# A change to a kernel

A Trainium2 kernel in Tile. Each change is traced through the code before it is run; then its result is given, and at the end why.

## The inputs

From the reference program:

~~~python
D_MODEL = 1024
BATCH = 1
SEQ = 256
DEPTH = 2
DEC_BATCH = 1
DEC_SEQ = 1024
PAST_LEN = 256
GRID_W = 64
EPS = 1e-6
H_A = 8
Q_LORA = 256
KV_LORA = 128
NOPE = 64
ROPE = 32
V_A = 64
D_A = H_A * V_A
ROPE_FREQ = ROPE // 4
ROPE_THETA = 10000.0
Q_BLOCK = 128
H_B = 4
DK_B = 128
DV_B = 128
D_B = H_B * DV_B
CONV_K = 3
CHUNK = 64
D_MIX = D_A + D_B
IN_SIZES = (Q_LORA, KV_LORA, ROPE, D_A, H_B * DK_B, H_B * DK_B, H_B * DV_B, D_B, 2 * H_B, 2 * H_B)
IN_DIM = Q_LORA + KV_LORA + ROPE + D_A + 2 * H_B * DK_B + H_B * DV_B + D_B + 4 * H_B
kernel_name = "hybrid_mla_gdn_diffusion_step"
F32 = jnp.float32
_drawn_inputs = setup_inputs
def setup_inputs(seed: int = 0) -> dict:
    key = jax.random.key(seed)
    ks = jax.random.split(key, 24)
    nrm = lambda k, shape, s: jax.random.normal(k, shape, F32) * s
    dt = jnp.exp(jax.random.uniform(ks[20], (DEPTH, 2, H_B), F32, np.log(1e-3), np.log(1e-1)))
    return {
        "x_prompt": nrm(ks[0], (BATCH, SEQ, D_MODEL), 1.0),
        "x_sample": nrm(ks[1], (DEC_BATCH, DEC_SEQ, D_MODEL), 1.0),
        "cache_ckv": nrm(ks[2], (DEC_BATCH, DEPTH, PAST_LEN, KV_LORA), 1.0),
        "cache_kpe": nrm(ks[3], (DEC_BATCH, DEPTH, PAST_LEN, ROPE), 1.0),
        "state_gdn": nrm(ks[4], (DEC_BATCH, DEPTH, 2, H_B, DK_B, DV_B), 0.1),
        "c": nrm(ks[5], (DEC_BATCH, D_MODEL), 1.0),
        "c_ctx": nrm(ks[6], (D_MODEL,), 1.0),
        "norm_w": 1.0 + nrm(ks[7], (DEPTH, D_MODEL), 0.02),
        "w_ada": nrm(ks[8], (DEPTH, D_MODEL, 3 * D_MODEL), D_MODEL ** -0.5),
        "b_ada": nrm(ks[9], (DEPTH, 3 * D_MODEL), 0.02),
        "w_in": nrm(ks[10], (DEPTH, D_MODEL, IN_DIM), D_MODEL ** -0.5),
        "q_a_norm": 1.0 + nrm(ks[11], (DEPTH, Q_LORA), 0.02),
        "w_qb": nrm(ks[12], (DEPTH, Q_LORA, H_A * (NOPE + ROPE)), Q_LORA ** -0.5),
        "kv_a_norm": 1.0 + nrm(ks[13], (DEPTH, KV_LORA), 0.02),
        "w_kvb": nrm(ks[14], (DEPTH, KV_LORA, H_A * (NOPE + V_A)), KV_LORA ** -0.5),
        "conv_w": nrm(ks[15], (DEPTH, CONV_K, 3 * H_B * DK_B), CONV_K ** -0.5),
        "a_log": jnp.log(jax.random.uniform(ks[16], (DEPTH, 2, H_B), F32, 1.0, 16.0)),
        "dt_bias": dt + jnp.log(-jnp.expm1(-dt)),
        "o_norm": 1.0 + nrm(ks[17], (DEPTH, DV_B), 0.02),
        "w_out": nrm(ks[18], (DEPTH, D_MIX, D_MODEL), D_MIX ** -0.5),
        "final_norm": 1.0 + nrm(ks[19], (D_MODEL,), 0.02),
    }
def setup_inputs(seed=0):
    import zlib
    import numpy as np
    out = dict(_drawn_inputs(seed))
    spreads = {}
    factors = {'cache_ckv': 4.987,
     'cache_kpe': 8.0,
     'q_a_norm': 8.0,
     'o_norm': 6.249,
     'final_norm': 2.829}
    for name, (base, spread) in spreads.items():
        noise = np.random.default_rng([zlib.crc32(name.encode()), seed]).standard_normal(out[name].shape)
        drawn = base * np.exp(spread * noise) if base else spread * noise
        out[name] = __import__('jax').numpy.asarray(drawn.astype(out[name].dtype))
    for name, factor in factors.items():
        out[name] = (out[name] * factor).astype(out[name].dtype)
    return out
~~~

## The kernel

This version passes the check below. Parts that the changes do not touch are left out, as marked.

~~~python
from collections import deque
from contextlib import ExitStack
import numpy as np
import concourse.bass as bass
from concourse import mybir
F32 = mybir.dt.float32
F32R = mybir.dt.float32r
AF = mybir.ActivationFunctionType
ALU = mybir.AluOpType
AX = mybir.AxisListType
PSUM = bass.MemoryType.PSUM
DRAM = bass.MemoryType.DRAM
P = 128
DM = 1024
KD = DM // P
SEQ = 256
NS = 1024
T = SEQ + NS
NT = T // P
PAST = 256
NK = T + PAST
DEPTH = 2
HA = 8
HB = 4
GW = 64
EPS = 1e-6
SCALE = 96.0 ** -0.5
BLK = ((0, 256), (256, 512), (768, 512))
TP = T + 2
NEG = -1e30
def coff(c):
    return c * P + (2 if c >= 2 else 0)
class Thread:
    def __init__(self, prio, gen, t):
        self.prio, self.gen, self.t = prio, gen, t
        self.q, self.wait = deque(), None
class Sched:
    LAT = {"PE": 190, "S": 200, "V": 180, "G": 150, "D": 900}
# ... lines 39 to 41 left out
    def __init__(self):
        self.th = []
        self.flags = set()
        self.t = 0.0
    def add(self, prio, gen):
        Sched.push(lambda: self.th.append(Thread(prio, gen, self.t)))
    def flag(self, name):
        Sched.push(lambda: self.flags.add(name))
    @staticmethod
    def push(f):
        if Sched.active is None:
            f()
        else:
            Sched.active.q.append(f)
    def run(self):
        while self.th:
            best = None
            for t in self.th:
                if t.q:
                    op = t.q[0]
# ... lines 62 to 68 left out
                if best is None or (r, t.prio) < best[:2]:
                    best = (r, t.prio, t)
            assert best, [(t.gen.__name__, t.wait) for t in self.th]
            r, _, t = best
            if t.q:
# ... lines 74 to 84 left out
            Sched.active = None
            self.th = [x for x in self.th if x.q or x.wait != "end"]
            if t.wait == "end" and t.q:
                t.gen, t.wait = iter(()), None
    @staticmethod
    def step(t):
        op = t.q.popleft()
        if isinstance(op, Op):
            op.emit()
        else:
            op()
    @staticmethod
    def span(x):
        if x.name not in Sched.wr:
            Sched.wr[x.name], Sched.rd[x.name] = [0.0] * 65, [0.0] * 65
        if x.space == PSUM:
# ... lines 101 to 109 left out
class Op:
    def __init__(self, call, eng, ns, outs, ins):
        self.call, self.eng, self.ns = call, eng, ns
        self.outs, self.ins = [Sched.span(x) for x in outs], [Sched.span(x) for x in ins]
        self.thread = Sched.active
        for n, _, _ in self.outs + self.ins:
            Sched.pending.setdefault(n, []).append(self)
    def start(self):
        s = Sched.clk.get(self.eng, 0.0)
        for n, a, b in self.ins:
            s = max(s, max(Sched.wr[n][a:b]))
        for n, a, b in self.outs:
            s = max(s, max(Sched.rd[n][a:b]))
            if self.eng != "PE":
                s = max(s, max(Sched.wr[n][a:b]))
            p = Sched.pred.get(n)
            if isinstance(p, float):
                s = max(s, p)
            elif p is not None:
                s = max(s, max(Sched.wr[p]), max(Sched.rd[p]))
        return s
    def emit(self):
        s = self.start()
        e = s + self.ns
        d = Sched.LAT[self.eng]
        Sched.clk[self.eng] = s + 450 if self.eng == "D" else e
        for n, a, b in self.ins:
            r = Sched.rd[n]
# ... lines 138 to 145 left out
class Eng:
    def __init__(self, eng, key):
        self.eng, self.key = eng, key
    def __getattr__(self, name):
        f = getattr(self.eng, name)
        def g(*a, **k):
            aps = [x for x in list(a[1:]) + list(k.values()) if hasattr(x, "start_partition")]
            acc = k.get("accum_out")
            outs = [a[0]] if acc is None else [a[0], acc]
            op = Op(lambda: f(*a, **k), self.key, self.ns(name, a, k, aps), outs, [x for x in aps if x is not acc])
            if Sched.active is None:
                op.emit()
            else:
                Sched.active.q.append(op)
        return g
# ... lines 161 to 186 left out
class Pool:
    def __init__(self, pool, bufs):
        self.pool, self.bufs, self.t0 = pool, bufs, Sched.clk.get("PE", 0.0)
    def tile(self, shape, dtype, tag=None, name=None, bufs=None):
        k = dict(name=name)
        p = self.t0
        if tag is not None:
            k["tag"] = tag
            h = Sched.hist.setdefault((id(self), tag), [])
            b = bufs or self.bufs
            if len(h) >= b:
                p = h[-b]
                while Sched.pending.get(p):
                    Sched.step(Sched.pending[p][0].thread)
        if bufs is not None:
            k["bufs"] = bufs
        t = self.pool.tile(shape, dtype, **k)
        Sched.span(t)
        Sched.pred[t.name] = p
        if tag is not None:
            h.append(t.name)
        return t
def body(tc, I, O):
# ... lines 210 to 214 left out
    def open_pool(stack, name, bufs=1, **k):
        return Pool(stack.enter_context(tc.tile_pool(name=name, bufs=bufs, **k)), bufs)
    PE, V, S, G, SY = Eng(nc.tensor, "PE"), Eng(nc.vector, "V"), Eng(nc.scalar, "S"), Eng(nc.gpsimd, "G"), Eng(nc.sync, "D")
    GD = Eng(nc.gpsimd, "D")
# ... lines 219 to 221 left out
    def bank(name):
        yield "bank"
        Sched.banks.remove(min(Sched.banks))
        t = pp.pool.tile([P, 512], F32, tag="mm", name=name)
        Sched.span(t)
        return t
    def free(t):
        Sched.push(lambda: Sched.banks.append(max(Sched.wr[t.name][0], Sched.rd[t.name][0])))
    def const(name, shape):
        t = cp.tile(shape, F32, name=name)
        SY.dma_start(t, I[name])
        return t
# ... lines 234 to 239 left out
    ones = cp.tile([P, 1], F32, name="ones")
    V.memset(ones, 1.0)
    twos = cp.tile([P, 64], F32, name="twos")
    V.memset(twos, 2.0)
    pw = cp.tile([P, 2], F32, name="pw")
    V.memset(pw[:, 0:1], -0.5)
    V.memset(pw[:, 1:2], 0.5)
    epsb = cp.tile([P, 1], F32, name="epsb")
    V.memset(epsb, EPS)
    adt = cp.tile([P, DEPTH, 2, 8], F32, name="adt")
    SY.dma_start(adt.rearrange("p a b c -> p (a b c)"), I["adt"].to_broadcast([P, DEPTH * 16]))
    sc = cp.tile([P, KD, 2], F32, name="sc")
    S.activation(sc, cvec.rearrange("p c k -> p k c"), AF.Silu)
    cwh = cp.tile([P, DEPTH, 12, 3], F32, name="cwh")
    V.tensor_scalar(cwh.rearrange("p a b c -> p (a b c)"), cwl.rearrange("p a b c -> p (a b c)"), 0.5, None, op0=ALU.mult)
    neg_ea = cp.tile([P, DEPTH, 8], F32, name="neg_ea")
    S.activation(neg_ea, adt[:, :, 0, :], AF.Exp)
    V.tensor_scalar(neg_ea, neg_ea, -1.0, None, op0=ALU.mult)
    onw = cp.tile([P, DEPTH, 1], F32, name="onw")
    V.tensor_scalar(onw, vecs[:, :, 11:12], 0.5, None, op0=ALU.mult)
    bada = const("bada", [P, DEPTH, 3, KD])
    modG = cp.tile([P, DEPTH, KD, 2], F32, name="modG")
    modA = cp.tile([P, DEPTH, KD, 2], F32, name="modA")
    modB = cp.tile([P, DEPTH, KD, 2], F32, name="modB")
    xs = dp.tile([T, DM], F32, name="xs")
    gates_d = dp.tile([8, P, T], F32, name="gates_d")
    qn_d = dp.tile([P, 2, T], F32, name="qn_d")
    ckv_d = dp.tile([P, T], F32, name="ckv_d")
    kpe_d = dp.tile([32, T], F32, name="kpe_d")
    o_d = dp.tile([8, P, T], F32, name="o_d")
    gate_d = dp.tile([DEPTH, 2, DM], F32, name="gate_d")
    def rsqrt_act(out, in_, scale=1.0, bias=0.0):
        S.activation(out, in_, AF.Ln, scale=scale, bias=bias)
        S.activation(out, out, AF.Exp, scale=-0.5)
    def ada(l, s, load, msb):
        for half in range(2):
            c0 = s * DM + half * 512
            pt = None
            for k in range(KD):
                w = load()
                SY.dma_start(w, I["w_ada"][l, k * P : (k + 1) * P, c0 : c0 + 512])
                yield 0
                if pt is None:
                    pt = yield from bank("adap")
                for j in range(4):
                    PE.matmul(pt[32 * j : 32 * j + 2, :P], sc[:, k, :], w[:, j * P : (j + 1) * P], start=(k == 0), stop=(k == KD - 1))
                yield 0
            for j in range(4):
                (V.tensor_copy if j % 2 else S.copy)(msb[32 * j : 32 * j + 2, :], pt[32 * j : 32 * j + 2, :P])
            free(pt)
            yield 0
            pt = yield from bank("modtp")
            PE.transpose(pt[:, 0:P], msb, ident)
            yield 0
            tp = pt[:, 0:P].rearrange("p (j x) -> p j x", x=32)[:, :, 0:2]
            ks = slice(half * 4, half * 4 + 4)
            mod = (modB, modA, modG)[s][:, l, ks]
            V.tensor_tensor(mod, tp, bada[:, l, s, ks].unsqueeze(2).to_broadcast([P, 4, 2]), op=ALU.add)
            free(pt)
            if s == 1:
                V.scalar_tensor_tensor(mod, in0=mod, scalar=1.0, in1=vecs[:, l, ks].unsqueeze(2).to_broadcast([P, 4, 2]), op0=ALU.add, op1=ALU.mult)
        if s == 2:
            for c in range(2):
                SY.dma_start(gate_d[l, c].rearrange("(k p) -> p k", p=P), modG[:, l, :, c])
    def norm_x(x, pool):
        junk = pool.tile([P, DM], mybir.dt.bfloat16, tag="junk", name="junk")
        ss = pool.tile([P, 1], F32, tag="ss", name="ss", bufs=4)
        S.activation(junk, x, AF.Square, accum_out=ss)
        rs = pool.tile([P, 1], F32, tag="rs", name="rs", bufs=4)
        V.tensor_scalar(ss, ss, 1.0 / DM, EPS, op0=ALU.mult, op1=ALU.add)
        G.tensor_tensor(rs, ss, pw[:, 0:1], op=ALU.pow)
        return rs
    def emit_h(l, t, x, hh, hl, pool):
# ... lines 313 to 316 left out
        xn = x if l == 0 else pool.tile([P, DM], F32, tag="xn", name="xn", bufs=1)
        V.tensor_scalar(xn, x, rs, None, op0=ALU.mult)
        yield 0
        for k0 in (0, 4):
# ... lines 321 to 325 left out
            hf = pool.tile([P, 4, P], F32, tag="hf", name="hf", bufs=2)
# ... lines 327 to 337 left out
    def alloc_h(hp):
        hh = [hp.tile([P, KD, n], F32R, name=f"hh{i}", tag=f"hh{i}") for i, (_, n) in enumerate(BLK)]
        hl = [hp.tile([P, KD, n], F32R, name=f"hl{i}", tag=f"hl{i}") for i, (_, n) in enumerate(BLK)]
        return hh, hl
    def mixer(l, hhl, hs):
        sd = Sched()
# ... lines 344 to 346 left out
        kqv_d = [dp.tile([3, P, TP], F32, name=f"kqv_d{l}_{h}") for h in range(HB)]
        ap = wd2 = bp = None
        fl = lambda t: t.rearrange("p a b c -> p (a b c)")
        thg = lambda: wp.tile([P, 512], F32, tag="thg", name="thg", bufs=2)
        st = lambda nm, sh=(P, 2, NT, HB): ap.tile(list(sh), F32, tag=nm, name=nm, bufs=1)
# ... lines 352 to 363 left out
        def open_gdn():
            nonlocal ap, wd2
            ap = open_pool(gs, f"a{l}", bufs=1)
            wd2 = [ap.tile([P, NT, P], F32, tag=f"wd{i}", name=f"wd{i}", bufs=1) for i in range(2)]
            for t in wd2:
                G.memset(t, 0.0)
            sd.flag("gdn")
        def init_thread():
# ... lines 372 to 374 left out
            for t in range(NT):
                x = ip.tile([P, DM], F32, tag="x", name="x", bufs=10)
                GD.dma_start(x, I["x"][t * P : (t + 1) * P, :])
                xt.append(x)
            msb = ip.tile([P, P], F32, tag="msb", name="msb", bufs=1)
            V.memset(msb, 0.0)
            for s in range(2):
                yield from ada(0, s, lambda: ip.tile([P, 512], F32, tag="wada", name="wada", bufs=14), msb)
# ... lines 383 to 386 left out
        def load_w(nm):
            M = 80 if nm == "misc" else P
            w = []
            for k0 in (0, 4):
                raw = wp.tile([P, 4, M], F32, tag="wr", name="wr", bufs=2)
                SY.dma_start(raw, srcs[nm][:, k0 : k0 + 4, :])
                hi = wp.tile([P, 4, M], F32R, tag="wh", name="wh", bufs=3)
                lo = wp.tile([P, 4, M], F32R, tag="wl", name="wl", bufs=3)
                w.append((raw, hi, lo))
            wtiles[nm] = w
        def split_w(nm, half):
            raw, hi, lo = wtiles[nm][half]
            V.tensor_copy(hi, raw)
            G.tensor_tensor(lo, raw, hi.bitcast(F32), op=ALU.subtract)
        st_ = {}
        def evac_misc(b, c0, n, ps):
            if b == 0:
                st_["zm"] = wp.tile([80, T], F32, tag="z", name="zm", bufs=2)
            S.copy(st_["zm"][:, c0 : c0 + n], ps[:80, :n])
            if b == 2:
                sd.flag("misc")
        def evac_conv(j, h, b, c0, n, ps):
            if b == 0:
                zp = wp.tile([P, T + 4], F32, tag="z", name="zp_sb", bufs=2)
# ... lines 411 to 419 left out
            y = wp.tile([P, 520], F32, tag="yc", name="yc", bufs=2)[:, : e - a]
# ... lines 421 to 423 left out
            th = wp.tile([P, 520], F32, tag="thc", name="thc", bufs=1)
# ... lines 425 to 429 left out
        def evac_gate(i, b, c0, n, ps):
            th = thg()
            S.activation(th[:, :n], ps[:, :n], AF.Tanh, scale=0.5)
            V.scalar_tensor_tensor(th[:, :n], in0=th[:, :n], scalar=1.0, in1=ps[:, :n], op0=ALU.add, op1=ALU.mult)
            SY.dma_start(gates_d[i, :, c0 : c0 + n], th[:, :n])
            if b == 2:
                sd.flag(f"gate{i}")
        def evac_lat(nm, b, c0, n, ps):
            if b == 0:
                lraw[nm] = wp.tile([P, T], F32, tag="z", name=nm, bufs=2)
            S.copy(lraw[nm][:, c0 : c0 + n], ps[:, :n])
            if nm != "l0":
                sd.add(1, lat_fin(nm, b, c0, n))
        def lat_fin(nm, b, c0, n):
# ... lines 444 to 455 left out
            rc = wp.tile([P, 4], F32, tag="rc", name="rc", bufs=2)
# ... lines 457 to 468 left out
            if b == 2:
# ... lines 470 to 473 left out
                else:
# ... lines 475 to 481 left out
                    for c in range(2):
                        SY.dma_start(O["new_ckv"][0, l, c * P : (c + 1) * P, :], sb[:, c * P : (c + 1) * P])
                    sd.flag("latk")
        evacs = {"misc": evac_misc}
        for nm in ("l0", "l1", "lk"):
            evacs[nm] = lambda b, c0, n, ps, nm=nm: evac_lat(nm, b, c0, n, ps)
        for h in range(HB):
# ... lines 489 to 493 left out
        def e_thread():
            for i in range(3 * 24):
                yield f"ev{i}"
                cur, b, c0, n, ps = evq[i]
                evacs[cur](b, c0, n, ps)
                free(ps)
                yield 0
            sd.flag("evac")
        def ada_thread():
            yield "gdn"
            load = lambda: wp.tile([P, 512], F32, tag="wa", name="wa", bufs=1)
            msb = wp.tile([P, P], F32, tag="msb", name="msb", bufs=1)
            G.memset(msb, 0.0)
            for ll, s in ((0, 2), (1, 0), (1, 1), (1, 2)):
                yield from ada(ll, s, load, msb)
            sd.flag("ada")
        def w_thread():
            order = ["misc", "k0", "q0", "v0", "gb0", "l0", "l1", "ga0", "ga1", "lk", "ga2", "ga3", "k1", "q1", "v1", "gb1", "k2", "q2", "v2", "gb2", "k3", "q3", "v3", "gb3"]
            need = {"q0": "misc2", "lk": "latq", "k1": "latk"}
            load_w(order[0])
            split_w(order[0], 0)
            split_w(order[0], 1)
            yield "gdn"
            for qi, cur in enumerate(order):
                nxt = order[qi + 1] if qi + 1 < len(order) else None
                if cur in need:
                    yield need[cur]
                M = 80 if cur == "misc" else P
                for b, (c0, n) in enumerate(BLK):
                    if b == 1 and nxt:
                        load_w(nxt)
                    if b == 2 and nxt:
                        split_w(nxt, 0)
                    ps = yield from bank("zp")
                    w = wtiles[cur]
                    for k in range(KD):
                        _, hi, lo = w[k // 4]
                        for i, (a, hx) in enumerate(((hi, hh), (hi, hl), (lo, hh))):
                            PE.matmul(ps[:M, :n], a[:, k % 4, :], hx[b][:, k, :], start=(k == 0 and i == 0), stop=(k == KD - 1 and i == 2))
                        yield 0
                    evq.append((cur, b, c0, n, ps))
                    sd.flag(f"ev{len(evq)-1}")
                if nxt:
                    split_w(nxt, 1)
            yield "evac"
            yield "latk"
            if l == 0:
                yield "ada"
            yield from open_attn()
        def s_thread():
# ... lines 544 to 546 left out
            kro = ap.tile([32, T], F32, tag="vtok", name="kro", bufs=1)
            kt2 = ap.tile([64, NS], F32, tag="oT", name="kt2", bufs=1)
            tab = ap.tile([64, NS], F32, tag="ktok", name="tab", bufs=1)
            SY.dma_start(tab, I["tab"][0:64, :])
            mtok = ap.tile([P, NT, 80], F32, tag="AI1", name="mtok", bufs=1)
# ... lines 552 to 569 left out
            t3 = ap.tile([P, 3, 80], F32, tag="AI0", name="t3", bufs=1)
# ... lines 571 to 606 left out
            grow = ap.tile([80, P], F32, tag="dm", name="grow", bufs=4)
            V.tensor_copy(grow, pr[:80, :P])
            free(pr)
            grow_d = dp.tile([2, NT, HB, P], F32, name=f"grow_d{l}")
# ... lines 611 to 613 left out
        def g_thread(h):
# ... lines 615 to 619 left out
            kq = ap.tile([P, 2, TP], F32, tag="kq", name="kq", bufs=1)
# ... lines 621 to 624 left out
            ktok = ap.tile([P, NT, P], F32, tag="ktok", name="ktok", bufs=1)
            vtok = ap.tile([P, NT, P], F32, tag="vtok", name="vtok", bufs=1)
            k2 = ap.tile([P, NT], F32, tag="k2", name="k2", bufs=2)
            for c0, m in groups:
# ... lines 629 to 635 left out
                for i in range(m):
                    jk = ap.tile([P, P], F32, tag="jk", name="jk", bufs=2)
                    S.activation(jk, ktok[:, c0 + i, :], AF.Square, accum_out=k2[:, c0 + i : c0 + i + 1])
            yield 0
            n2 = ap.tile([P, NT], F32, tag="n2", name="n2", bufs=2)
            V.tensor_scalar(n2, k2, EPS, None, op0=ALU.add)
            nn = ap.tile([P, NT], F32, tag="nn", name="nn", bufs=2)
            G.tensor_tensor(nn, n2, pw[:, 1:2].to_broadcast([P, NT]), op=ALU.pow)
            V.reciprocal(n2, n2)
            bp = ap.tile([P, 2, NT], F32, tag="bp", name="bp", bufs=2)
# ... lines 646 to 649 left out
            AI = [ap.tile([P, NT, 2, P], F32, tag=f"AI{d}", name=f"AI{d}", bufs=1) for d in range(2)]
            TT = [AI[d][:, :, 0, :] for d in range(2)]
            glx = ap.tile([P, 2, NT], F32, tag="glx", name="glx", bufs=2)
            def load_rb(c):
                t = ap.tile([P, 2, 2, P], F32, tag="g2", name="rb", bufs=2)
                for d in range(2):
                    SY.dma_start(t[:, d], grow_d[d, c : c + 2, h, :].unsqueeze(0).to_broadcast([P, 2, P]))
                return t
            diag_d = dp.tile([2, 4, 32, NT, 32], F32, name=f"diag_d{l}_{h}")
# ... lines 659 to 661 left out
            for c in range(NT + 1):
                if c < NT:
# ... lines 664 to 674 left out
                    for d in range(2):
                        dm = ap.tile([P, P], F32, tag="dm", name="dm", bufs=4)
# ... lines 677 to 686 left out
            for d in range(2):
                cd = ap.tile([P, NT, 32], F32, tag="cd", name="cd", bufs=2)
# ... lines 689 to 693 left out
            braw = ap.tile([104, 32, 32], F32, tag="bk0", name="braw", bufs=1)
            blk = ap.tile([104, 32, 32], F32, tag="bk1", name="blk", bufs=1)
# ... lines 696 to 701 left out
            vt = ap.tile([P, TP], F32, tag="oT", name="vt", bufs=1)
# ... lines 703 to 712 left out
            yield 0
            S.copy(blk[64:104], braw[64:104].rearrange("p a b -> p b a"))
            W = ap.tile([104, 32, 32], F32, tag="bk0", name="W", bufs=1)
            G.memset(W, 0.0)
            G.memset(W.rearrange("p a b -> p (a b)")[:, 0:1024:33], 1.0)
            yield 0
            for j in range(31):
                n = 31 - j
                tmp = ap.tile([104, 256], F32, tag="wtmp", name="wtmp", bufs=1)
# ... lines 722 to 726 left out
            WP = ap.tile([104, 32, 32], F32, tag="bk1", name="WP", bufs=1)
            S.copy(WP, W.rearrange("p a b -> p b a"))
            w_d = dp.tile([2, 2, NT, 4, 32, 32], F32, name=f"w_d{l}_{h}")
            for d in range(2):
                for q, src in ((d, W), (1 - d, WP)):
                    SY.dma_start(w_d[d, q].rearrange("c b j i -> (c b) j i"), src[64 * d : 64 * d + 40])
            kdb = ap.tile([P, 2, NT], F32, tag="kdb", name="kdb", bufs=2)
# ... lines 734 to 738 left out
            q2 = ap.tile([P, NT], F32, tag="q2", name="q2", bufs=2)
            for c0, m in groups:
# ... lines 741 to 745 left out
                for i in range(m):
                    jk = ap.tile([P, P], F32, tag="jk", name="jk2", bufs=2)
                    S.activation(jk, pt[:, i, :], AF.Square, accum_out=q2[:, c0 + i : c0 + i + 1])
                free(bk)
            V.tensor_scalar(q2, q2, EPS, 128.0 * EPS, op0=ALU.add, op1=ALU.mult)
            for d in range(2):
                for b in range(4):
                    bs_ = slice(32 * b, 32 * b + 32)
                    SY.dma_start(wd2[d][bs_, :, bs_], w_d[d, 0, :, b].rearrange("c j i -> j c i"))
            yield 0
            Hs = [ap.tile([P, NT, P], F32, tag=f"bk{d}", name="H", bufs=1) for d in range(2)]
            for c0, m in groups:
                for d in range(2):
                    bk = yield from bank("ph")
                    ph = b4(bk)
                    for i in range(m):
                        PE.matmul(ph[:, i, :], AI[d][:, c0 + i, 0, :], wd2[d][:, c0 + i, :])
                    (S.copy if d else V.tensor_copy)(Hs[d][:, c0 : c0 + m], ph[:, :m])
                    free(bk)
                    yield 0
            for d in range(2):
                for b in range(4):
                    bs_ = slice(32 * b, 32 * b + 32)
                    SY.dma_start(TT[d][bs_, :, bs_], w_d[d, 1, :, b].rearrange("c j i -> j c i"))
            yield 0
            for step in range(3):
                for c0, m in groups:
# ... lines 773 to 776 left out
                    for d in range(2):
                        if d == 0:
                            j = 2 - step
                            k0, k1, i0, i1 = (96, 128, 96, 128) if step == 0 else (64, 128, 64, 128) if step == 1 else (0, 128, 32, 128)
                        else:
                            j = 1 + step
                            k0, k1, i0, i1 = (0, 32, 0, 32) if step == 0 else (0, 64, 0, 64) if step == 1 else (0, 128, 0, 96)
                        for i in range(m):
                            PE.matmul(px[32 * j : 32 * j + 32, i, i0:i1], Hs[d][k0:k1, c0 + i, 32 * j : 32 * j + 32], TT[d][k0:k1, c0 + i, i0:i1])
                        ev.append((j, i0, i1))
                    for d, (j, i0, i1) in enumerate(ev):
                        dst, src = TT[d][32 * j : 32 * j + 32, c0 : c0 + m, i0:i1], px[32 * j : 32 * j + 32, :m, i0:i1]
                        if d == 0:
                            V.tensor_scalar(dst, src, -1.0, None, op0=ALU.mult)
                        else:
                            S.mul(dst, src, -1.0)
                    free(bk)
            yield 0
            oT = ap.tile([P, NT, P], F32, tag="oT", name="oT", bufs=1)
# ... lines 796 to 798 left out
            for ci, (d, cs, samp) in enumerate(chains):
                state[ci] = None
                if samp:
                    state[ci] = ap.tile([P, P], F32, tag=f"S{ci}", name=f"S{ci}", bufs=2)
                    SY.dma_start(state[ci], I["state_gdn"][0, l, d, h])
            for n in range(8):
                act = [(ci, d, cs[n], samp, n == len(cs) - 1) for ci, (d, cs, samp) in enumerate(chains) if n < len(cs)]
                rr, kps, us, p1s, p2s, p3s = {}, {}, {}, {}, {}, {}
                ru = [ap.tile([P, 2, 2, P], F32, tag="g2", name="ru", bufs=2) for _ in range((len(act) + 1) // 2)]
                rus = {a[0]: ru[i // 2][:, i % 2] for i, a in enumerate(act)}
                for ci, d, c, samp, last in act:
                    if not (samp and last):
                        kps[ci] = ap.tile([P, P], F32, tag="kp", name="kp", bufs=4)
# ... lines 812 to 839 left out
                for ci, d, c, samp, last in act:
                    if ci in kps:
                        s2 = ap.tile([P, P], F32, tag=f"S{ci}", name=f"S{ci}", bufs=2)
# ... lines 843 to 859 left out
                for ci, d, c, samp, last in act:
# ... lines 861 to 863 left out
                    else:
                        S.copy(oT[:, c, :], po[:, 0, :])
                        seen.add(c)
                    if old[ci] is not None:
                        V.scalar_tensor_tensor(oT[:, c, :], in0=po[:, 1, :], scalar=pos_eg[:, d, c, h : h + 1], in1=oT[:, c, :], op0=ALU.mult, op1=ALU.add)
                    free(bk)
            sd.flag(f"scan{h}")
            o2 = ap.tile([P, NT], F32, tag="o2", name="o2", bufs=2)
            for c in range(NT):
                jk = ap.tile([P, P], F32, tag="jk", name="jk3", bufs=2)
                S.activation(jk, oT[:, c, :], AF.Square, accum_out=o2[:, c : c + 1])
            V.scalar_tensor_tensor(o2, in0=o2, scalar=1.0 / 128, in1=q2, op0=ALU.mult, op1=ALU.add)
            G.tensor_tensor(o2, o2, pw[:, 0:1].to_broadcast([P, NT]), op=ALU.pow)
            yield 0
# ... lines 878 to 880 left out
            for b, (c0, n) in enumerate(BLK):
                gt = ap.tile([P, 512], F32, tag="g2", name="gt", bufs=2)
# ... lines 883 to 889 left out
                SY.dma_start(o_d[4 + h, :, c0 : c0 + n], gt[:, :n])
            sd.flag(f"done{h}")
        Kt, Q, vvt, at = [], [], {}, {}
        def open_attn():
            nonlocal bp
            ws.close()
            hs.close()
            bp = open_pool(bs, f"b{l}", bufs=1, side="right")
            ckv = at["ckv"] = bp.tile([P, NK], F32, tag="ckv", name="ckv")
            SY.dma_start(ckv[:, 0:T], ckv_d)
            wk = at["wk"] = bp.tile([P, 512], F32, tag="wk", name="wk")
            SY.dma_start(wk, I["w_k"][l])
            qn = at["qn"] = bp.tile([P, 2, T], F32, tag="qn", name="qn")
            kpe = bp.tile([96, NK], F32, tag="vv", name="kpe", bufs=2)
            cc = bp.tile([P, 2, P], F32, tag="pe", name="cc", bufs=3)
            ck = bp.tile([P, 2, 32], F32, tag="pe", name="ck", bufs=3)
            SY.dma_start(cc, I["cache_ckv"][0, l].rearrange("(c p) f -> p c f", p=P))
            SY.dma_start(ck, I["cache_kpe"][0, l].rearrange("(c p) f -> p c f", p=P))
            SY.dma_start(kpe[64:96, 0:T], kpe_d)
            SY.dma_start(qn, qn_d)
            tab = at["tab"] = bp.tile([P, NS], F32, tag="tab", name="tab")
            SY.dma_start(tab[64:128, :], I["tab"][64:128, :])
            wv = at["wv"] = bp.tile([P, 512], F32, tag="wv", name="wv")
            SY.dma_start(wv, I["w_v"][l])
            pt = yield from bank("cct")
            for c in range(2):
                PE.transpose(pt[:, c * P : (c + 1) * P], cc[:, c, :], ident)
            V.tensor_copy(ckv[:, T:NK], pt[:, :PAST])
            free(pt)
            pt = yield from bank("ckt")
            for c in range(2):
                PE.transpose(pt[0:32, c * P : (c + 1) * P], ck[:, c, :], ident)
            V.tensor_copy(kpe[64:96, T:NK], pt[0:32, :PAST])
            free(pt)
            for s in range(2):
                hi = bp.tile([P, NK], F32R, tag=f"Kh{s}", name=f"Kh{s}")
                lo = bp.tile([P, NK], F32R, tag=f"Kl{s}", name=f"Kl{s}")
                Kt.append((hi, lo))
                G.memset(hi[96:97, :].bitcast(F32), 1.0)
                G.memset(lo[96:97, :].bitcast(F32), 0.0)
                S.copy(hi[64:96, :], kpe[64:96, :])
                G.tensor_tensor(lo[64:96, :], kpe[64:96, :], hi[64:96, :].bitcast(F32), op=ALU.subtract)
                qh = bp.tile([P, T], F32R, tag=f"Qh{s}", name=f"Qh{s}")
                ql = bp.tile([P, T], F32R, tag=f"Ql{s}", name=f"Ql{s}")
                Q.append((qh, ql))
                G.memset(ql[96:97, :].bitcast(F32), 0.0)
            for h in range(HA):
                sd.add(3, prep(h))
                sd.add(4, main(h))
            sd.add(5, pre_c())
        def prep(h):
# ... lines 941 to 944 left out
            wq = bp.tile([P, 2, P], F32, tag="wq", name="wq", bufs=2)
            SY.dma_start(wq, I["w_qb"][l][:, :, h, :])
            kh, kl = Kt[s]
            for k0 in (0, 768):
                pt = yield from bank("kp")
                for j in range(2):
                    PE.matmul(pt[64 * j : 64 * j + 64, :384], wk[:, h * 64 : h * 64 + 64], ckv[:, k0 + 384 * j : k0 + 384 * j + 384])
                yield 0
                for j in range(2):
                    S.copy(kh[0:64, k0 + 384 * j : k0 + 384 * j + 384], pt[64 * j : 64 * j + 64, :384])
                for j in range(2):
                    sl = slice(k0 + 384 * j, k0 + 384 * j + 384)
                    V.tensor_tensor(kl[0:64, sl], pt[64 * j : 64 * j + 64, :384], kh[0:64, sl].bitcast(F32), op=ALU.subtract)
                free(pt)
                yield 0
            hi, lo = Q[s]
            mx = bp.tile([P, NT], F32, tag="mx", name="mx", bufs=2)
            mp = bp.tile([P, 8, 3], F32, tag="mp", name="mp", bufs=2)
            def qblock(b):
# ... lines 964 to 972 left out
                else:
                    t0 = c0 - SEQ
                    q32 = bp.tile([P, 512], F32, tag="q32", name="q32", bufs=2)
                    q33 = bp.tile([P, 512], F32, tag="q33", name="q33", bufs=1)
# ... lines 977 to 984 left out
            def mxp(t, x0, xn, out, reps=1):
                pt = yield from bank("pm")
                for r in range(reps):
                    PE.matmul(pt[:, r * 256 : r * 256 + xn], hi[0:96, (t + r) * P : (t + r + 1) * P], kh[0:96, x0 : x0 + xn])
                yield 0
                if reps == 1:
                    V.tensor_reduce(out, pt[:, 0:xn], axis=AX.X, op=ALU.max)
                else:
                    V.tensor_reduce(out, pt.rearrange("p (a b) -> p a b", a=2), axis=AX.X, op=ALU.max)
                free(pt)
# ... lines 995 to 1008 left out
            mt = bp.tile([NT, P], F32, tag="mt", name="mt", bufs=2)
            S.mul(mt, pt[0:NT, 0:P], -1.0)
            free(pt)
            md = dp.tile([1, T], F32, name=f"mx_d{l}_{h}")
            SY.dma_start(md.rearrange("o (t f) -> (o t) f", f=P), mt)
            SY.dma_start(hi[96:97, :].bitcast(F32), md)
            if s == 0:
                vv = vvt[p] = bp.tile([P, NK // P, P], F32, tag="vv", name="vv", bufs=2)
                for c0 in (0, 4, 8):
# ... lines 1018 to 1020 left out
                    yield 0
                    S.copy(vv[:, c0 : c0 + 4, :], pt.rearrange("p (a b) -> p a b", a=4))
                    free(pt)
            yield 0
            sd.flag(f"prep{h}")
        def main(h):
            s, p, e = h % 2, h // 2, h % 2
            if h:
                yield f"main{h-1}"
            yield f"prep{h}"
            (kh, kl), (qh, ql) = Kt[s], Q[s]
            vv = vvt[p]
            ga = bp.tile([P, 640], F32, tag="ga", name="ga", bufs=2)
            rows = slice(64 * e, 64 * e + 64)
            for x in range(2):
                SY.dma_start(ga[64 * x : 64 * x + 64, 0:P], gates_d[p, rows, x * P : (x + 1) * P])
                SY.dma_start(ga[64 * x : 64 * x + 64, P:640], gates_d[p, rows, SEQ + x * 512 : SEQ + (x + 1) * 512])
            for kts, c0, n, g0 in ((range(0, 2), 0, P, 0), (range(2, NK // P), SEQ, 512, P)):
                po = yield from bank("po")
                def pv(kt, pe):
                    for x in range(2):
                        PE.matmul(po[64 * x : 64 * x + 64, :n], vv[:, kt, rows], pe[:, x, :n], start=(kt == kts[0]), stop=(kt == kts[-1]))
                prev = acc = None
                for kt in kts:
                    if acc is None:
                        pe = acc = bp.tile([P, 2, 512], F32, tag="pe0", name="pe0", bufs=2)
                    else:
                        pe = bp.tile([P, 2, 512], F32, tag="pe", name="pe", bufs=3)
                    for x in range(2):
                        if n < 512 and x:
                            continue
                        w = 2 * n if n < 512 else n
                        sp = yield from bank("sp")
                        cs = slice(c0 + x * n, c0 + x * n + w)
                        for i, (a, q) in enumerate(((kh, qh), (kh, ql), (kl, qh))):
                            PE.matmul(sp[:, :w], a[0:97, kt * P : (kt + 1) * P], q[0:97, cs], start=(i == 0), stop=(i == 2))
                        if n < 512:
                            S.activation(pe[:, :, :n], sp[:, :w].rearrange("p (a b) -> p a b", a=2), AF.Exp, scale=SCALE)
                        else:
                            S.activation(pe[:, x, :], sp, AF.Exp, scale=SCALE)
                        free(sp)
                        yield 0
                    if prev:
                        pv(*prev)
                        if prev[0] > kts[0]:
                            (V if kt % 4 == 3 else G).tensor_tensor(acc[:, :, :n], acc[:, :, :n], prev[1][:, :, :n], op=ALU.add)
                        yield 0
                    prev = (kt, pe)
                pv(*prev)
                G.tensor_tensor(acc[:, :, :n], acc[:, :, :n], prev[1][:, :, :n], op=ALU.add)
                sd.add(2, finish(h, po, acc, n // P, c0, n, ga[:, g0 : g0 + n]))
                yield 0
            sd.flag(f"main{h}")
        def finish(h, po, acc, m, c0, n, ga):
            p, e = h // 2, h % 2
# ... lines 1076 to 1079 left out
            ob = bp.tile([P, 512], F32, tag="ob", name="ob", bufs=2)
# ... lines 1081 to 1089 left out
            nfin.append(h)
            if len(nfin) == 2 * HA:
                sd.flag("attn")
        def pre_c():
            yield f"done{HB-1}"
            gs.close()
            cw = open_pool(cs, f"cw{l}", bufs=1)
            xs_ = ExitStack()
            cx = open_pool(xs_, f"cx{l}", bufs=1)
            yield 0
            for e in range(8):
                hi = cw.tile([P, DM], F32R, tag=f"woh{e}", name=f"woh{e}")
                lo = cw.tile([P, DM], F32R, tag=f"wol{e}", name=f"wol{e}")
                wo.append((hi, lo))
                for hf in range(2):
                    raw = cx.tile([P, 512], F32, tag="wor", name="wor", bufs=8)
                    sl = slice(hf * 512, hf * 512 + 512)
                    SY.dma_start(raw, I["w_out"][l, e * P : (e + 1) * P, sl])
                    wor.append((hi[:, sl], lo[:, sl], raw))
                    yield 0
                    if len(wor) >= 8:
                        split_wo(wor.pop(0), e)
            while wor:
                split_wo(wor.pop(0), len(wor) // 2)
                yield 0
            xs_.close()
            c0 = open_pool(cs, f"c0{l}", bufs=1)
            cc_[0] = c0
            load_gate(0, c0)
            sd.add(4.5, load_c())
            sd.add(5, mm_thread())
        wor = []
        def split_wo(w, e):
            hi, lo, raw = w
            (S.copy if e % 2 else V.tensor_copy)(hi, raw)
            (V if len(wor) % 2 else G).tensor_tensor(lo, raw, hi.bitcast(F32), op=ALU.subtract)
        def open_c():
            yield "attn"
            bs.close()
            if l < DEPTH - 1:
                nxt.extend(alloc_h(open_pool(nhs, f"hp{l+1}", bufs=1, side="right")))
            pc = cc_[1] = open_pool(ps_, f"c{l}", bufs=1, side="right")
            if l == DEPTH - 1:
                cc_["fn"] = pc.tile([P, DM], F32, tag="fn", name="fn")
                SY.dma_start(cc_["fn"], I["final_norm"].to_broadcast([P, DM]))
            load_gate(2, pc)
            sd.flag("C")
        def load_c():
            for t in range(NT):
# ... lines 1139 to 1142 left out
                x = cc_[0 if t % 3 == 0 else 1].tile([P, DM], F32, tag="x", name="x", bufs=1 if t % 3 == 0 else 2)
                SY.dma_start(x, (I["x"] if l == 0 else xs)[t * P : (t + 1) * P, :])
                pool = cc_[t % 2]
                of = pool.tile([P, 8, P], F32, tag="of", name="of")
# ... lines 1147 to 1149 left out
                oh = pool.tile([P, 8, P], F32R, tag="oh", name="oh")
                ol = pool.tile([P, 8, P], F32R, tag="ol", name="ol")
# ... lines 1152 to 1154 left out
                xt[t], ot[t] = x, (oh, ol)
                sd.flag(f"ld{t}")
        def load_gate(t, pool):
            gb[t] = pool.tile([P, DM], F32, tag="gbc", name="gbc", bufs=1)
            SY.dma_start(gb[t], gate_d[l, t // 2 : t // 2 + 1, :].to_broadcast([P, DM]))
        def fin(t):
# ... lines 1161 to 1163 left out
            if l < DEPTH - 1:
                SY.dma_start(xs[t * P : (t + 1) * P, :], x)
                yield 0
                yield from emit_h(l + 1, t, x, nxt[0], nxt[1], pool)
                sd.flag(f"fin{t}")
            else:
                rs = norm_x(x, pool)
                yield 0
                y = pool.tile([P, DM], F32, tag="hf", name="y", bufs=2)
# ... lines 1173 to 1178 left out
        def mm_thread():
            for t in range(NT):
# ... lines 1181 to 1183 left out
                for hf in range(2):
# ... lines 1185 to 1190 left out
                    if t:
                        tm = cc_[1].tile([P, 512], F32, tag="tm", name="tm", bufs=2)
                    else:
                        tm = cc_[0].tile([P, 512], F32, tag="of", name="tm0")
# ... lines 1195 to 1200 left out
        wo, nfin, nxt, cc_, xt, ot, gb = [], [], [], {}, {}, {}, {}
# ... lines 1202 to 1221 left out
_OUTS = {
# ... lines 1223 to 1228 left out
def layout(inp):
    A = {k: np.asarray(v) for k, v in inp.items()}
    f = np.float32
    R = {}
# ... lines 1233 to 1245 left out
    misc = np.concatenate([kp, kp[:, :, sw], w[:, :, 2976:2992]], axis=2)
# ... lines 1247 to 1253 left out
        qc.append(np.concatenate(parts, axis=-1))
# ... lines 1255 to 1282 left out
def kernel(**inputs):
    import concourse.bacc as bacc
    import concourse.tile as tile
    from concourse.bass_utils import run_bass_kernel_spmd
    arrays = layout(inputs)
    nc = bacc.Bacc("TRN2", target_bir_lowering=False, num_devices=1)
    ins = {k: nc.dram_tensor("in_" + k, v.shape, F32, kind="ExternalInput").ap() for k, v in arrays.items()}
    outs = {k: nc.dram_tensor("out_" + k, s, F32, kind="ExternalOutput").ap() for k, s in _OUTS.items()}
    with tile.TileContext(nc) as tc:
        body(tc, ins, outs)
    r = run_bass_kernel_spmd(nc, [{"in_" + k: v for k, v in arrays.items()}], core_ids=[0])
    return tuple(r.results[0]["out_" + k] for k in _OUTS)
~~~

## The check

Each version is built for the chip and then run in the instruction-level simulator with its race detector on. The run must end, and the outputs must be finite and agree with the reference within bounds. A version can fail by a data race, a semaphore race, a deadlock, NaN or inf, wrong values, a read of memory that it has not written, or a refusal by the build. The simulator fills memory that was never written with NaN and refuses most reads of bytes that still belong to an earlier tile. Tile gives a tile its slot at its first write; tiles of one tag take their slots in the order in which the code first writes them, while other ready work may be reordered; a deadlock over slots is found when the kernel is built. The race detector takes semaphore waits and drains, with what follows from them, as order. Queue order serves between TensorE's matmuls and transposes, except in the row-tile case below; on another engine it does not order a compute instruction's write after an earlier compute instruction's read, whatever the distance. It also counts as data races, when nothing orders them, two engines on one PSUM bank and 32-partition quadrant, reads included; two matmuls from different row tiles of one tiling mode into one bank and quadrant; and two Pool instructions in which different Q7 cores both read or both write the same 16 partitions, the cores being counted from each operand's start partition. A wait on an engine's compute instruction covers its earlier compute instructions. Most reads of SBUF or PSUM bytes last written under another tensor's name are refused, padding included.

## Change 1, to the kernel above

~~~diff
--- before.py
+++ after.py
@@ -28,6 +28,7 @@
 BLK = ((0, 256), (256, 512), (768, 512))
 TP = T + 2
 NEG = -1e30
+GH = 1
 def coff(c):
     return c * P + (2 if c >= 2 else 0)
 class Thread:
@@ -120,7 +121,7 @@
             s = max(s, max(Sched.wr[n][a:b]))
         for n, a, b in self.outs:
             s = max(s, max(Sched.rd[n][a:b]))
-            if self.eng != "PE":
+            if self.eng not in ("PE", "D"):
                 s = max(s, max(Sched.wr[n][a:b]))
             p = Sched.pred.get(n)
             if isinstance(p, float):
@@ -508,8 +509,8 @@
                 yield from ada(ll, s, load, msb)
             sd.flag("ada")
         def w_thread():
-            order = ["misc", "k0", "q0", "v0", "gb0", "l0", "l1", "ga0", "ga1", "lk", "ga2", "ga3", "k1", "q1", "v1", "gb1", "k2", "q2", "v2", "gb2", "k3", "q3", "v3", "gb3"]
-            need = {"q0": "misc2", "lk": "latq", "k1": "latk"}
+            order = ['misc', 'k0', 'q0', 'v0', 'l0', 'l1', 'lk', 'k1', 'q1', 'v1', 'gb0', 'gb1', 'k2', 'q2', 'v2', 'gb2', 'k3', 'q3', 'v3', 'gb3', 'ga0', 'ga1', 'ga2', 'ga3']
+            need = {'q0': 'misc2', 'lk': 'latq', 'k1': 'latk'}
             load_w(order[0])
             split_w(order[0], 0)
             split_w(order[0], 1)
@@ -727,9 +728,17 @@
             WP = ap.tile([104, 32, 32], F32, tag="bk1", name="WP", bufs=1)
             S.copy(WP, W.rearrange("p a b -> p b a"))
             w_d = dp.tile([2, 2, NT, 4, 32, 32], F32, name=f"w_d{l}_{h}")
-            for d in range(2):
-                for q, src in ((d, W), (1 - d, WP)):
-                    SY.dma_start(w_d[d, q].rearrange("c b j i -> (c b) j i"), src[64 * d : 64 * d + 40])
+            for q in range(2):
+                for d in range(2):
+                    SY.dma_start(w_d[d, q].rearrange("c b j i -> (c b) j i"), (WP if d != q else W)[64 * d : 64 * d + 40])
+            def place(q, dst):
+                for d in range(2):
+                    wc = ap.tile([P, NT, 32], F32, tag="cd", name="wc", bufs=2)
+                    SY.dma_start(wc, w_d[d, q].rearrange("c b j i -> (b j) c i"))
+                    yield 0
+                    for b in range(4):
+                        bs_ = slice(32 * b, 32 * b + 32)
+                        (S.copy if d else V.tensor_copy)(dst[d][bs_, :, bs_], wc[bs_])
             kdb = ap.tile([P, 2, NT], F32, tag="kdb", name="kdb", bufs=2)
             for d in range(2):
                 V.tensor_tensor(kdb[:, d], glx[:, d], gc[:, d, :, h], op=ALU.subtract)
@@ -748,10 +757,7 @@
                     S.activation(jk, pt[:, i, :], AF.Square, accum_out=q2[:, c0 + i : c0 + i + 1])
                 free(bk)
             V.tensor_scalar(q2, q2, EPS, 128.0 * EPS, op0=ALU.add, op1=ALU.mult)
-            for d in range(2):
-                for b in range(4):
-                    bs_ = slice(32 * b, 32 * b + 32)
-                    SY.dma_start(wd2[d][bs_, :, bs_], w_d[d, 0, :, b].rearrange("c j i -> j c i"))
+            yield from place(0, wd2)
             yield 0
             Hs = [ap.tile([P, NT, P], F32, tag=f"bk{d}", name="H", bufs=1) for d in range(2)]
             for c0, m in groups:
@@ -763,10 +769,7 @@
                     (S.copy if d else V.tensor_copy)(Hs[d][:, c0 : c0 + m], ph[:, :m])
                     free(bk)
                     yield 0
-            for d in range(2):
-                for b in range(4):
-                    bs_ = slice(32 * b, 32 * b + 32)
-                    SY.dma_start(TT[d][bs_, :, bs_], w_d[d, 1, :, b].rearrange("c j i -> j c i"))
+            yield from place(1, TT)
             yield 0
             for step in range(3):
                 for c0, m in groups:
@@ -889,6 +892,10 @@
                 free(pt)
                 SY.dma_start(o_d[4 + h, :, c0 : c0 + n], gt[:, :n])
             sd.flag(f"done{h}")
+        def rank(prio):
+            for t in sd.th:
+                if t.gen.__name__ == "g_thread":
+                    t.prio = prio
         Kt, Q, vvt, at = [], [], {}, {}
         def open_attn():
             nonlocal bp
@@ -933,6 +940,7 @@
                 ql = bp.tile([P, T], F32R, tag=f"Ql{s}", name=f"Ql{s}")
                 Q.append((qh, ql))
                 G.memset(ql[96:97, :].bitcast(F32), 0.0)
+            rank(4.5)
             for h in range(HA):
                 sd.add(3, prep(h))
                 sd.add(4, main(h))
@@ -1023,6 +1031,8 @@
                     free(pt)
             yield 0
             sd.flag(f"prep{h}")
+            if h == GH:
+                rank(2)
         def main(h):
             s, p, e = h % 2, h // 2, h % 2
             if h:
@@ -1087,9 +1097,9 @@
             free(po)
             for x in range(2):
                 SY.dma_start(o_d[p, 64 * e : 64 * e + 64, c0 + x * n : c0 + (x + 1) * n], ob[64 * x : 64 * x + 64, :n])
-            nfin.append(h)
-            if len(nfin) == 2 * HA:
-                sd.flag("attn")
+            nfin.append(c0)
+            if nfin.count(c0) == HA:
+                sd.flag(f"attn{c0}")
         def pre_c():
             yield f"done{HB-1}"
             gs.close()
@@ -1124,7 +1134,8 @@
             (S.copy if e % 2 else V.tensor_copy)(hi, raw)
             (V if len(wor) % 2 else G).tensor_tensor(lo, raw, hi.bitcast(F32), op=ALU.subtract)
         def open_c():
-            yield "attn"
+            yield "attn0"
+            yield f"attn{SEQ}"
             bs.close()
             if l < DEPTH - 1:
                 nxt.extend(alloc_h(open_pool(nhs, f"hp{l+1}", bufs=1, side="right")))
@@ -1142,6 +1153,8 @@
                     yield f"fin{t-3}"
                 x = cc_[0 if t % 3 == 0 else 1].tile([P, DM], F32, tag="x", name="x", bufs=1 if t % 3 == 0 else 2)
                 SY.dma_start(x, (I["x"] if l == 0 else xs)[t * P : (t + 1) * P, :])
+                if t == 0:
+                    yield "attn0"
                 pool = cc_[t % 2]
                 of = pool.tile([P, 8, P], F32, tag="of", name="of")
                 SY.dma_start(of, o_d[:, :, t * P : (t + 1) * P].rearrange("e p t -> p e t"))
~~~

### Trace

1. Hunks in order.
- `GH = 1`: a new constant.
- `Op.start`: "D" joins "PE" in skipping the write-after-write term of the timing estimate.
- `w_thread`: `order` is permuted; `need` keeps its keys. Touches tags `z`, `wr/wh/wl`, `thg` and flags.
- `w_d` writes are reordered, and `place` is added: tag `cd`, tile `wc` [128,10,32], engine copies into `wd2` or `TT`.
- Two groups of eight strided DMAs are replaced by `place(0, wd2)` and `place(1, TT)`.
- `rank` rewrites `prio` of `g_thread` threads, called in `open_attn` and at the end of `prep(1)`.
- `nfin` now holds `c0`; flags `attn0` and `attn256` replace `attn`; `open_c` and `load_c` wait on them.

2. `start`. It only computes a number used to choose what is emitted next. Tile derives its dependencies from emitted instructions, so a lower estimate removes no semaphore between accesses whose emission order stays the same. `emit` still goes through the same object. Order inside one thread's `q` is unchanged. Closed within one thread.

3. `order`. Count: misc 1, k0 q0 v0 3, l0 l1 lk 3, k1 q1 v1 3, gb0 gb1 2, k2 q2 v2 gb2 4, k3 q3 v3 gb3 4, ga0..ga3 4, total 24. `e_thread` expects 3*24 = 72, which matches. No name is lost or repeated.

4. Does the `z` tag (2 slots) reuse a tile too early? Printed `z` writers are misc, conv pieces and latents; gates use `thg`. The old `z` sequence is misc k0 q0 v0 l0 l1 lk k1 q1 v1 ..., and with the gates removed the new one is identical. q0 takes misc's slot after `misc2`; lk takes l0's after `latq`; k1 takes l1's after `latk`. With l1 and lk adjacent, `w_thread` now idles at `yield need["lk"]`. `latq` comes from `lat_fin`, added by `e_thread`, which needs only `ev` flags already raised for l1 and free banks. No circle. `load_w("lk")` at block 1 of l1 precedes the wait but touches only weight tags: `wh` has 3 slots, and each weight set takes 2, exactly as for any neighbour.

5. Could a gate be read before it is stored? `main` reads `gates_d[p]`, but it is added by `open_attn` after `yield "evac"`, and ga3 is the last item evacuated before that flag. For GDN head 0, gb0 moved from fifth to eleventh. The reader sits in unprinted lines 878-889; `evac_gate` raises `gate{i}` at b == 2 and no printed line consumes it, so the consumer is in a left-out line. `w_thread` waits for no flag of `g_thread` past "gdn", so such a wait always ends. A residual question is whether head 1 takes tag `oT` for `vt` while head 0 stalls before its last `oT` reads; lines 615-619 and 696-701 hold the waits and are not printed. Not decidable there, and the flag `done{h}` exists for that purpose.

6. `w_d` contents. Old: `w_d[d,d]` from W, `w_d[d,1-d]` from WP. New: `(WP if d != q else W)`: (q0,d0) W, (q0,d1) WP, (q1,d0) WP, (q1,d1) W. The same four, with rows 64d..64d+39 = NT*4.

7. `place` indexing. `w_d[d,q]` is [10,4,32,32] with strides 4096, 1024, 32, 1. `(b j)` merges, since 1024 = 32*32: 128 rows of step 32, then c, then i. Partition 32b+j receives (c,b,j,:). Old DMA for b=1: partition 32+j, c, columns 32..63. New: `wc[32:64]` to `dst[32:64, :, 32:64]`, the same elements. b=0 and b=3 give 0:32 and 96:128 likewise. Shapes are [32,10,32] on both sides.

8. Legality. `S.copy` and `V.tensor_copy` read and write SBUF fp32 with starts 0, 32, 64, 96 on both sides, one input each. `TT` is a view of `AI` with c step 256 elements within the partition, and partitions come from dim 0 only, as the Trainium skill's "SBUF — State Buffer" demands. Only one SBUF input exists, so these copies cannot be the earlier instruction of the two-quadrant hang rule.

9. Slots of `cd`. Sequence per head: cd0, cd1, wc0, wc1, wc0', wc1'. `bufs=2`; wc0 needs cd0 released, and `Pool.tile` steps the owning thread while ops on `h[-2]` are pending. The cd readers precede in the same generator. wc0' needs wc0's four copies, emitted before `ph` work. Head 1's cd follows its AI tiles, bufs=1, whose reuse must already follow head 0's use of `AI` after `place`. No slot cycle; size is unchanged at 1280 bytes.

10. Waits lost with the removed DMAs? RAW on `w_d` becomes a dependency of the DMA into `wc`, and WAR on `wd2` against the previous head's `ph` matmuls and WAR on `AI` against this head's `ph` matmuls (which read `AI[d][:, c0+i, 0, :]`) become dependencies of the copies, all tracked by Tile. `wd2` zeros off the diagonal were written by `G.memset` and stay. Every diagonal block of `wd2` is written before `ph` reads all 128 columns. In the triangular steps, step 0 for d=0 reads `TT[96:128, ., 96:128]`, written by b=3. The negating copies write off-diagonal columns, later in the same thread. Closed by thread order.

11. `rank`. `for t in sd.th` changes only `prio`, no list edit. 4.5 and 2 compare with ints. Suspicion: `run` sets `t.gen = iter(())` when a generator ends with ops queued, and a tuple iterator has no `__name__`, so a `rank` call in that window would raise. At `open_attn` the call comes after several yields and two banks, long after `e_thread`'s last flag. At the end of `prep(1)`, a `finish(0, ...)` or `prep(0)` thread could be draining. Whether it does depends on lines 62-84 and 941-944, left out. The emission order is fixed at build, so this either always happens or never; it stays an unresolved risk.

12. Does the priority swap starve anything into a cycle? `min(r, prio)` decides only among ready work; flags and banks are unchanged. g_threads hold banks only up to `free`. Closed.

13. `attn` flags. `finish` runs for c0 = 0 and 256, each for h = 0..7. At the eighth append of 0, `attn0` is pushed behind that thread's own `o_d` DMAs; `f"attn{SEQ}"` is `attn256`. Earlier finishes append while their DMAs may be queued, but heads are serial through `main{h-1}` and `finish` has a high priority, with a head of work between. `open_c` waits for both before `bs.close()`, as before. No printed reader of plain "attn" remains.

14. `load_c`, t = 0: x and `of` come from `cc_[0]`, opened before `load_c` is added. `of` reads `o_d[:, :, 0:128]`: heads 0-3 pairs from c0=0 finishes (columns 0:256), guarded by `attn0`; rows 4-7 by `done3` in `pre_c`. The added wait only delays the read. t = 1 uses `cc_[1]`, set before "C"; its guard in lines 1139-1142 is untouched. `attn0` needs nothing from `load_c`, so no cycle.

15. Weighing. Data placement, slots and flags hold on the printed lines. The riskiest new access is the `place(1, TT)` copy over AI blocks that `ph` matmuls read; it is closed by the emitted order in one thread plus Tile's tracked WAR. Residual risks are the `__name__` lookup in `rank` and the later gb0 against unprinted waits. A pass is forecast.

Verdict before the run: it passes the check (chance of passing: 82 in 100).

### Result

The version passed the check.

## Why change 1 passed

A near version produced NaN or inf:

~~~text
NonfiniteError: o_d_105 has 8192 nan elements, 6.25%
~~~

From that version to this one (the hunks that bear on the fault; 8 others are left out):

~~~diff
--- before.py
+++ after.py
@@ -1088,7 +1098,7 @@
             for x in range(2):
                 SY.dma_start(o_d[p, 64 * e : 64 * e + 64, c0 + x * n : c0 + (x + 1) * n], ob[64 * x : 64 * x + 64, :n])
-            nfin.append(h)
-            if len(nfin) == 2 * HA:
-                sd.flag("attn")
+            nfin.append(c0)
+            if nfin.count(c0) == HA:
+                sd.flag(f"attn{c0}")
         def pre_c():
             yield f"done{HB-1}"
@@ -1125,5 +1135,6 @@
             (V if len(wor) % 2 else G).tensor_tensor(lo, raw, hi.bitcast(F32), op=ALU.subtract)
         def open_c():
-            yield "attn"
+            yield "attn0"
+            yield f"attn{SEQ}"
             bs.close()
             if l < DEPTH - 1:
@@ -1143,4 +1154,6 @@
                 x = cc_[0 if t % 3 == 0 else 1].tile([P, DM], F32, tag="x", name="x", bufs=1 if t % 3 == 0 else 2)
                 SY.dma_start(x, (I["x"] if l == 0 else xs)[t * P : (t + 1) * P, :])
+                if t == 0:
+                    yield "attn0"
                 pool = cc_[t % 2]
                 of = pool.tile([P, 8, P], F32, tag="of", name="of")
~~~

The place most likely to break is the first read of `o_d` in `load_c`. `pre_c` adds `load_c` after `done3`, which covers only the GDN rows `o_d[4 + h]`. For t = 0, `x` and `of` both come from `cc_[0]`, so nothing printed in the near version ties this read to attention. Its only attention flag, "attn", is waited on in `open_c`.

The message fits this read. 8192 is 6.25% of 131072, and `of` is [128, 8, 128] = 131072 elements. 8192 = 64 × 128 is one head's `64 * e : 64 * e + 64` rows over one token tile. So one head's c0 = 0 `finish` had not stored when tile 0 was read, likely head 7 in layer 0, since `o_d` is allocated once and layer 1 would find old finite data. Tile can order a read only after writes already emitted.

In this version `nfin.append(c0)` with `nfin.count(c0) == HA` raises `attn0` after the eighth c0 = 0 finish, behind that thread's stores. `load_c` yields on "attn0" before `of` is loaded. `open_c` waits for both flags, so it keeps its old meaning. The original kernel prints no t = 0 wait either; its different emission timing likely protected it, unless a left-out line did. The rule follows from the code and the message.

On a chip. No chip run of this version is shown, and a pass in the simulator leaves that open.

The trace in hindsight. Step 14 decided it: it named the t = 0 read of `o_d[:, :, 0:128]`, its `attn0` guard for the attention rows and `done3` for rows 4-7. It did not see that without the wait this read has no printed guard. "The added wait only delays the read" undersells it, since that delay separates this pass from the NaN. Step 15 then named `place(1, TT)` as the riskiest access, while the near run points to `load_c`.

The result settles step 11's doubt about `__name__` and step 5's about the later gb0 and tag `oT`, for this build. Both rested on left-out lines, as did t = 1's guard in step 14. Step 13's claim that earlier heads' stores are emitted before the flag rested on likely timing, not on a line; the pass shows it held here.

To carry over. When a change to emission order or priorities lets a consumer thread start earlier, list every producer of the DRAM tile that its first iteration reads, and find the flag that makes each producer's write be emitted before that read.
